# A change to a kernel

A Trainium2 kernel in raw Bass. Each change is traced through the code before it is run; then its result is given, and at the end why.

## The inputs

From the reference program:

~~~python
D_MODEL = 1024
BATCH = 1
SEQ = 256
DEPTH = 1
DEC_BATCH = 1
DEC_SEQ = 64
PAST_LEN = 512
CHUNK = 64
Q_BLOCK = 128
FOX_HD = 64
FOX_HEADS = (D_MODEL // 2) // FOX_HD
FOX_W = FOX_HEADS * FOX_HD
DIFF_HD = 64
DIFF_HEADS = (D_MODEL // 2) // (2 * DIFF_HD)
DIFF_W = DIFF_HEADS * 2 * DIFF_HD
MIX_WIDTH = FOX_W + DIFF_W
OFF_FQ = 0
OFF_FK = OFF_FQ + FOX_W
OFF_FV = OFF_FK + FOX_W
OFF_FF = OFF_FV + FOX_W
OFF_DQ = OFF_FF + FOX_HEADS
OFF_DK = OFF_DQ + DIFF_W
OFF_DV = OFF_DK + DIFF_W
IN_COLS = OFF_DV + DIFF_W
NUM_BUCKETS = 32
MAX_DISTANCE = 128
N_EXPERTS = 32
TOP_K = 4
D_FF = D_MODEL
SWIGLU_LIMIT = 7.0
SWIGLU_ALPHA = 1.702
PLE_DIM = 256
NORM_EPS = 1e-6
SUBLN_EPS = 1e-5
NEG_INF = -1e30
FORGET_BIAS_INIT = 2.0
kernel_name = "fox_diff_hybrid_moe_stream_step"
_drawn_inputs = setup_inputs
def setup_inputs(seed: int = 0) -> dict:
    key = jax.random.key(seed)
    ks = iter(jax.random.split(key, 40))
    f32 = jnp.float32
    def nrm(shape, scale=1.0):
        return jax.random.normal(next(ks), shape, f32) * scale
    inp = {}
    inp["x_prompt"] = nrm((BATCH, SEQ, D_MODEL))
    inp["x_sample"] = nrm((DEC_BATCH, DEC_SEQ, D_MODEL))
    inp["p_prompt"] = nrm((DEPTH, BATCH, SEQ, PLE_DIM))
    inp["p_sample"] = nrm((DEPTH, DEC_BATCH, DEC_SEQ, PLE_DIM))
    inp["cache_fox_k"] = nrm((DEPTH, DEC_BATCH, PAST_LEN, FOX_HEADS, FOX_HD))
    inp["cache_fox_v"] = nrm((DEPTH, DEC_BATCH, PAST_LEN, FOX_HEADS, FOX_HD))
    inp["cache_fox_logf"] = jax.nn.log_sigmoid(FORGET_BIAS_INIT + nrm((DEPTH, DEC_BATCH, PAST_LEN, FOX_HEADS)))
    inp["cache_diff_k"] = nrm((DEPTH, DEC_BATCH, PAST_LEN, DIFF_HEADS, 2, DIFF_HD))
    inp["cache_diff_v"] = nrm((DEPTH, DEC_BATCH, PAST_LEN, DIFF_HEADS, 2 * DIFF_HD))
    inp["g_mix"] = 1.0 + nrm((DEPTH, D_MODEL), 0.02)
    inp["w_in"] = nrm((DEPTH, D_MODEL, IN_COLS), D_MODEL ** -0.5)
    inp["b_forget"] = FORGET_BIAS_INIT + nrm((DEPTH, FOX_HEADS), 0.1)
    inp["diff_lambda"] = nrm((DEPTH, 4, DIFF_HD), 0.1)
    inp["diff_subln_g"] = 1.0 + nrm((DEPTH, 2 * DIFF_HD), 0.02)
    inp["rel_bias_table"] = nrm((NUM_BUCKETS, DIFF_HEADS), 0.1)
    inp["w_o"] = nrm((DEPTH, MIX_WIDTH, D_MODEL), MIX_WIDTH ** -0.5)
    inp["g_ffn"] = 1.0 + nrm((DEPTH, D_MODEL), 0.02)
    inp["w_router"] = nrm((DEPTH, D_MODEL, N_EXPERTS), D_MODEL ** -0.5)
    inp["b_router"] = nrm((DEPTH, N_EXPERTS), 0.01)
    inp["w_gate"] = nrm((DEPTH, N_EXPERTS, D_MODEL, D_FF), D_MODEL ** -0.5)
    inp["b_gate"] = nrm((DEPTH, N_EXPERTS, D_FF), 0.01)
    inp["w_up"] = nrm((DEPTH, N_EXPERTS, D_MODEL, D_FF), D_MODEL ** -0.5)
    inp["b_up"] = nrm((DEPTH, N_EXPERTS, D_FF), 0.01)
    inp["w_down"] = nrm((DEPTH, N_EXPERTS, D_FF, D_MODEL), D_FF ** -0.5)
    inp["b_down"] = nrm((DEPTH, N_EXPERTS, D_MODEL), 0.01)
    inp["g_ple"] = 1.0 + nrm((DEPTH, D_MODEL), 0.02)
    inp["w_ple_gate"] = nrm((DEPTH, D_MODEL, D_MODEL), D_MODEL ** -0.5)
    inp["w_ple_proj"] = nrm((DEPTH, PLE_DIM, D_MODEL), PLE_DIM ** -0.5)
    inp["g_final"] = 1.0 + nrm((D_MODEL,), 0.02)
    return inp
def setup_inputs(seed=0):
    import zlib
    import numpy as np
    out = dict(_drawn_inputs(seed))
    spreads = {}
    factors = {'b_gate': 8.0, 'b_up': 8.0, 'b_down': 8.0, 'g_ple': 44.966, 'g_final': 7.454}
    for name, (base, spread) in spreads.items():
        noise = np.random.default_rng([zlib.crc32(name.encode()), seed]).standard_normal(out[name].shape)
        drawn = base * np.exp(spread * noise) if base else spread * noise
        out[name] = jnp.asarray(drawn.astype(out[name].dtype))
    for name, factor in factors.items():
        out[name] = (out[name] * factor).astype(out[name].dtype)
    return out
~~~

## The kernel

This version passes the check below. Parts that the changes do not touch are left out, as marked.

~~~python
from contextlib import ExitStack
import itertools
import math
import numpy as np
import concourse.bass as bass
from concourse import mybir
F32 = mybir.dt.float32
BF16 = mybir.dt.bfloat16
I32 = mybir.dt.int32
U32 = mybir.dt.uint32
ALU = mybir.AluOpType
ACT = mybir.ActivationFunctionType
AXX = mybir.AxisListType.X
P = 128
D = 1024
DC = D // P
SEQ, DEC, PAST = 256, 64, 512
NTOK = SEQ + DEC
ROWS = [128, 128, 64]
COL = [64, 192, 0]
NT = 3
FH, HD = 8, 64
DH = 4
GW = 512
# ... lines 25 to 30 left out
NE, TOPK = 32, 4
LIMIT, ALPHA = 7.0, 1.702
NB, MAXD = 32, 128
KEYS = PAST + NTOK
SLOTS = 64
RUNS = NTOK // SLOTS
# ... lines 37 to 43 stand in the diff
CHUNK_SLOTS = 8
SC = [(0, 128), (128, 384), (384, 960)]
SW = 960
BC = [(512, 640), (384, 640), (0, 576)]
BW = 640
def t5_ranges():
    nb, me = NB // 2, NB // 4
    rels = list(range(-(PAST + P - 1), P))
    out = []
    for rel in rels:
        n = abs(rel)
        nf = np.float32(max(n, me))
        large = me + int(np.float32(np.log(nf / np.float32(me)) / np.float32(math.log(MAXD / me))) * np.float32(nb - me))
        b = (nb if rel > 0 else 0) + (n if n < me else min(large, nb - 1))
        if out and out[-1][0] == b:
            out[-1][2] = rel
        else:
            out.append([b, rel, rel])
    return out, rels[0]
def build(nc, A, O):
    ctx = ExitStack()
    with ctx:
        def sb(name, shape, dt=F32):
            return ctx.enter_context(nc.sbuf_tensor(name, shape, dt))
        def sem(name):
            return ctx.enter_context(nc.semaphore(name))
        ps = ctx.enter_context(nc.psum_tensor("ps", [P, 8, 512], F32))
        psf = ps[:, :, :].rearrange("p b n -> p (b n)")
        ring = sb("ring", [P, RING, DC * 512])
        early = sb("early", [P, 2, DC * 512])
        X = sb("X", [P, NT, D])
        H = sb("H", [P, NT, D])
        hT = sb("hT", [P, DC, NTOK])
        area = sb("area", [P, 9216])
# ... lines 78 to 97 left out
        def cut(n):
            nonlocal a
            a += n
            return area[:, a - n:a]
        tokT = cut(GW).rearrange("p (c n s) -> p c n s", c=QC, n=2)
        actT = cut(GW).rearrange("p (c n s) -> p c n s", c=QC, n=2)
        tok_rows, gate, sig, up, act, yrow = [cut(GW) for _ in range(6)]
        past_rows = a
        bias32 = area[0:3 * NE, 0:3 * D]
        bparts = cut(3 * D // 2)[0:3 * NE, :].bitcast(BF16).rearrange("p (r n) -> p r n", r=3)
        sel = cut(SLOTS // 2)[0:3 * NE, :].bitcast(BF16)
        ident_e = cut(NE)[0:3 * NE, :]
# ... lines 110 to 118 stand in the diff
        mask = masks[:, TOPK - 1]
        first = cut(COLS)
        mask4 = cut(NT * P).rearrange("p (t n) -> p t n", t=NT)
        pair_of = cut(P)
        thr = cut(1)
        eid = cut(1)
        need = cut(1)
# ... lines 126 to 130 left out
        ident = sb("ident", [P, P])
# ... lines 132 to 148 left out
        mx = sb("mx", [P, 16, NT])
        rs = sb("rs", [P, 16, NT])
        ri = sb("ri", [P, 16, NT])
        cc = sb("cc", [P, DH, NT])
        lam = sb("lam", [P, 4])
# ... lines 154 to 165 stand in the diff
        bvec = ring[0:DH, 2, 3072:3840]
        zvec = ring[0:DH, 1, 0:768]
        squares_of = ring[:, 2, 3072:4096].rearrange("p (t n) -> p t n", t=2)
        chunks = ring[:, 3:5, :].rearrange("p b n -> p (b n)")
        wv = piece(0)
        wout = [piece(3), piece(4)]
        wple = early[:, :, :].rearrange("p b n -> p (b n)").rearrange("p (c n) -> p c n", c=DC)
        ple = ring[:, 0, 0:NT * D].rearrange("p (t n) -> p t n", t=NT)
        wproj = ring[:, 2, 0:2048].rearrange("p (c n) -> p c n", c=2)
        pT = ring[:, 2, 2048:2688].rearrange("p (c n) -> p c n", c=2)
# ... lines 176 to 183 stand in the diff
        x_in, g_in, small_in, kc_in, vc_in, ff_in, tab_in = [sem(n) for n in ("x_in", "g_in", "small_in", "kc_in", "vc_in", "ff_in", "tab_in")]
        bias_in, bias_part, bias_rest, rel_out, rel_rows, rel_in, out_dma = [sem(n) for n in ("bias_in", "bias_part", "bias_rest", "rel_out", "rel_rows", "rel_in", "out_dma")]
        wqk = [sem(f"wqk{i}") for i in range(CHUNK_SLOTS)]
        wv_in, wout_in = sem("wv_in"), sem("wout_in")
        consts = sem("consts")
        logs_out, logs_in = sem("logs_out"), [sem("logs_in0"), sem("logs_in1")]
        dve_seq, act_seq, pool_seq = sem("dve_seq"), sem("act_seq"), sem("pool_seq")
        sumsq, rstd_ok, rows_ok = sem("sumsq"), sem("rstd_ok"), sem("rows_ok")
        gT_ps, gT_sb = sem("gT_ps"), sem("gT_sb")
        hT_ps, hT_sb = sem("hT_ps"), sem("hT_sb")
        kc_ps, kc_sb = sem("kc_ps"), sem("kc_sb")
        ff_ps, zabs, lse, lf_ok = sem("ff_ps"), sem("zabs"), sem("lse"), sem("lf_ok")
        ct_ps, ct_sb = sem("ct_ps"), sem("ct_sb")
        u_ps, u_sb = sem("u_ps"), sem("u_sb")
        kr_ps, kr_sb = sem("kr_ps"), sem("kr_sb")
        s_ps, s_sb, exp_ok, prob_ok = sem("s_ps"), sem("s_sb"), sem("exp_ok"), sem("prob_ok")
        pt_ps, pt_sb, o_ps, o_sb = sem("pt_ps"), sem("pt_sb"), sem("o_ps"), sem("o_sb")
        sub_ss, sub_rstd, mixed_ok = sem("sub_ss"), sem("sub_rstd"), sem("mixed_ok")
        wo_ps, x1_ok = sem("wo_ps"), sem("x1_ok")
# ... lines 203 to 218 stand in the diff
        OFF = {(1, "q"): OFF_D, (1, "k"): OFF_D + GW, (1, "v"): OFF_D + 2 * GW, (0, "q"): 0, (0, "k"): GW, (0, "v"): 2 * GW}
        PRODUCTS = [(1, "q", 0), (1, "k", 0),
                    (1, "q", 1), (1, "k", 1), (1, "v", 0), (1, "v", 1), (1, "v", 2),
                    (1, "q", 2), (1, "k", 2),
# ... lines 223 to 231 left out
        CHUNKS = [i for i, (x, kind, m) in enumerate(PRODUCTS) if kind != "v"]
# ... lines 233 to 254 left out
        def lin(i, m, a=0):
            reg, c = i
            return c * m + a if reg is None else reg * m + (c * m + a)
        def item(i, d=0):
            return (i[0], i[1] + d)
        def gate_bank(t):
# ... lines 261 to 268 stand in the diff
        def _(sp):
            sp.dma_start(X[:, 0:2, :], A["x_prompt"][0].rearrange("(t p) n -> p t n", p=P)).then_inc(x_in, 16)
            sp.dma_start(X[0:DEC, 2, :], A["x_sample"][0]).then_inc(x_in, 16)
            for x, n in enumerate(("cache_fox_k", "cache_diff_k")):
# ... lines 273 to 275 left out
            def load_chunk(k):
                x, kind, m = PRODUCTS[CHUNKS[k]]
                o = OFF[x, kind] + m * P
                sp.dma_start(chunk(k), w_in[:, :, o:o + P]).then_inc(wqk[k % CHUNK_SLOTS], 16)
            def load_values(x):
                sp.dma_start(wv, w_in[:, :, OFF[x, "v"]:OFF[x, "v"] + GW]).then_inc(wv_in, 16)
# ... lines 282 to 288 left out
            def load(e, s):
                src = wexp[s // 2][bass.ds(e, 1), s % 2].rearrange("a p c n -> (a p) c n") if not isinstance(e, int) else wexp[s // 2][e, s % 2]
                sp.dma_start(ring[:, s, :].rearrange("p (c n) -> p c n", c=QC), src).then_inc(wst[s], 16)
            def wait_used(i, s):
                sp.wait_ge(piece_used, lin(i, PPI, s + 1))
            def load_logs(h):
                if h >= 2:
                    sp.wait_ge(s_sb, 2 * DH + h - 1)
                sp.dma_start(logs[:, h % 2, :], cscr[h:h + 1, :].to_broadcast([P, KEYS])).then_inc(logs_in[h % 2], 16)
# ... lines 298 to 310 left out
            for h in range(2):
                sp.dma_start(wout[h], w_o[:, :, h * GW:(h + 1) * GW]).then_inc(wout_in, 16)
# ... lines 313 to 318 left out
            for r, nm in enumerate(("b_gate", "b_up", "b_down")):
                for k in range(3):
                    sp.dma_start(bias32[k * NE:(k + 1) * NE, r * D:(r + 1) * D], A[nm][0]).then_inc(bias_in, 16)
# ... lines 322 to 329 left out
            sp.wait_ge(items_ok, 1)
            n1 = sp.value_load(cnti[0:1, 0:1], min_val=NE - 1, max_val=ITEMS - 1)
# ... lines 332 to 336 left out
            wait_used((n1, 0), 2)
            sp.dma_start(wproj, A["w_ple_proj"][0].rearrange("(c p) n -> p c n", p=P)).then_inc(tail_in[1], 16)
            wait_used((n1, 0), 3)
            sp.dma_start(prow[:, 0:2, :], A["p_prompt"][0, 0].rearrange("(t p) n -> p t n", p=P)).then_inc(tail_in[2], 16)
            sp.dma_start(prow[0:DEC, 2, :], A["p_sample"][0, 0]).then_inc(tail_in[2], 16)
            sp.dma_start(gfin, A["g_final"].rearrange("(a n) -> a n", a=1).to_broadcast([P, D])).then_inc(tail_in[2], 16)
            sp.wait_ge(rows_ok, 3 * NT + 2)
            sp.dma_start(O["y_prompt"][0].rearrange("(t p) n -> p t n", p=P), H[:, 0:2, :]).then_inc(y_out, 16)
            sp.wait_ge(rows_ok, 4 * NT)
            sp.dma_start(O["y_sample"][0], H[0:DEC, 2, :]).then_inc(y_out, 16)
            sp.wait_ge(y_out, 32)
        @block.gpsimd
        def _(pool):
            g = nc.gpsimd
            n = 0
            def link(ins):
                nonlocal n
                n += 1
                ins.then_inc(pool_seq, 1)
                pool.wait_ge(pool_seq, n)
# ... lines 357 to 360 left out
            tri(ident[:, :], 0, P, ALU.is_equal, 0.0).then_inc(consts, 1)
# ... lines 362 to 369 left out
            g.memset(ones[:, :], 1.0).then_inc(consts, 1)
            def power(tile, width, scale, eps, src_sem, src_n, dst_sem):
                pool.wait_ge(src_sem, src_n)
                link(g.tensor_scalar(tile, tile, scale, eps, ALU.mult, ALU.add))
                g.tensor_tensor(tile, tile, half[0:tile.shape[0], 0:width], ALU.pow).then_inc(dst_sem, 1)
            def norm_power(k, t):
                power(ss[0:ROWS[t], k, t:t + 1], 1, 1.0 / D, EPS, sumsq, NT * k + t + 1, rstd_ok)
            pool.wait_ge(consts, 2)
            for t in range(NT):
                norm_power(0, t)
# ... lines 380 to 388 stand in the diff
            pool.wait_ge(rel_out, 16)
            g.dma_start(rscr.rearrange("h p n -> p h n")[:, :, 0:768], rvec.unsqueeze(0).to_broadcast([P, DH, 768])).then_inc(rel_rows, 16)
            pool.wait_ge(rel_rows, 16)
            skew = bass.AP(rscr.tensor, P - 1, [[768, P], [769 * P, DH], [1, BW]])
# ... lines 393 to 407 left out
            for k in (2, 1):
                pool.wait_ge(bias_part, 3 - k)
                v = bias32[0:k * NE, :]
                g.tensor_tensor(v, v, bparts[0:k * NE, :, :].rearrange("p r n -> p (r n)"), ALU.subtract).then_inc(bias_rest, 1)
# ... lines 412 to 418 stand in the diff
                rr = slice(NE * j, NE * (j + 1))
# ... lines 420 to 447 stand in the diff
        @block.scalar
        def _(act_e):
            s = nc.scalar
            n = 0
            def link(ins):
                nonlocal n
                n += 1
                ins.then_inc(act_seq, 1)
                act_e.wait_ge(act_seq, n)
# ... lines 457 to 460 left out
            def squares(k, t):
                r = ROWS[t]
                s.activation(H[0:r, t, :], X[0:r, t, :], ACT.Square, accum_out=ss[0:r, k, t:t + 1]).then_inc(sumsq, 1)
            def evac_T(k, gi):
                for c in range(DC):
                    act_e.wait_ge(hT_ps, DC * k + c + 1)
                    s.activation(hT[:, c, :], ps[:, c, 0:NTOK], ACT.Copy, scale=gT[:, 8 * gi + c:8 * gi + c + 1]).then_inc(hT_sb, 1)
            act_e.wait_ge(x_in, 32)
            for t in range(NT):
                squares(0, t)
            s.dma_start(bf[:, :], A["b_forget"].to_broadcast([P, FH])).then_inc(small_in, 16)
            s.dma_start(dlam, A["diff_lambda"].rearrange("a b c -> a (b c)").to_broadcast([P, 4 * HD])).then_inc(small_in, 16)
            s.dma_start(subg[:, :], A["diff_subln_g"].to_broadcast([P, P])).then_inc(small_in, 16)
            s.dma_start(br[:, :], A["b_router"].to_broadcast([P, NE])).then_inc(small_in, 16)
            s.dma_start(gE[:, :, :], A["g_ffn"][0].rearrange("(h p c) -> p h c", h=2, c=QC)).then_inc(small_in, 16)
            s.dma_start(wr[:, :, :], A["w_router"][0].rearrange("(c p) n -> p c n", p=P)).then_inc(small_in, 16)
            act_e.wait_ge(gT_sb, 1)
            evac_T(0, 0)
            act_e.wait_ge(zabs, 1)
            act_e.wait_ge(consts, 2)
            link(s.activation(z[:, 2, :], z[:, 1, :], ACT.Exp, scale=-1.0))
            s.activation(z[:, 3, :], z[:, 2, :], ACT.Ln, bias=ones[:, 0:1]).then_inc(lse, 1)
            def evac_product(i):
                x, kind, m = PRODUCTS[i]
                act_e.wait_ge(u_ps, i + 1)
# ... lines 486 to 498 left out
            act_e.wait_ge(zabs, 2)
            s.activation(lam[:, 2:4], lam[:, 0:2], ACT.Exp).then_inc(lse, 1)
            def evac_PT(i):
                act_e.wait_ge(pt_ps, i + 1)
                if i >= 2:
                    act_e.wait_ge(o_ps, i - 1)
                s.activation(PTs[:, i % 2, 0:384], ps[:, 4, 0:384], ACT.Copy)
                s.activation(PTs[:, i % 2, 384:640], ps[:, 5, 0:256], ACT.Copy)
                s.activation(PTs[0:64, i % 2, 640:704], ps[0:64, 5, 256:320], ACT.Copy).then_inc(pt_sb, 1)
            def evac_O(i):
                act_e.wait_ge(o_ps, i + 1)
# ... lines 510 to 516 left out
            def exponents(u):
                act_e.wait_ge(s_sb, u + 1)
# ... lines 519 to 541 left out
            for j, c in enumerate((4, 5, 6, 7, 0, 1, 2, 3)):
                act_e.wait_ge(hT_ps, DC + j + 1)
                s.activation(hT[:, c, :], ps[:, c, 0:NTOK], ACT.Copy).then_inc(hT_sb, 1)
            parts = bparts.rearrange("p r n -> p (r n)")
            act_e.wait_ge(bias_in, 16 * 9)
            s.activation(parts, bias32, ACT.Copy).then_inc(bias_part, 1)
            for k in (2, 1):
                act_e.wait_ge(bias_rest, 3 - k)
                s.activation(parts[0:k * NE, :], bias32[0:k * NE, :], ACT.Copy).then_inc(bias_part, 1)
            for t in range(NT):
                act_e.wait_ge(x1_ok, 2 * (t + 1))
                squares(1, t)
# ... lines 554 to 571 stand in the diff
            trip(FIRST)
            act_e.wait_ge(items_ok, 1)
            n1 = act_e.value_load(cnti[0:1, 0:1], min_val=NE - 1, max_val=ITEMS - 1)
            with act_e.Fori(0, n1) as j:
                trip((j, 1))
            act_e.wait_ge(pT_ps, 1)
            s.activation(pT, psf[:, 0:1024].rearrange("p (c n) -> p c n", c=2)[:, :, 0:NTOK], ACT.Copy).then_inc(pT_sb, 1)
            for t in range(NT):
                r = ROWS[t]
                act_e.wait_ge(pj_ps, t + 1)
                s.activation(ple[0:r, t, :], psf[0:r, ple_bank(t) * 512:(ple_bank(t) + 2) * 512], ACT.Copy).then_inc(pj_sb, 1)
            act_e.wait_ge(x2_ok, 1)
            squares(2, 0)
            def evac_tile(t):
                r = ROWS[t]
                act_e.wait_ge(hT_ps, 2 * DC + t + 1)
                for c in range(DC):
                    ins = s.activation(hT[:, c, COL[t]:COL[t] + r], ps[:, 4 + c // 4, (c % 4) * P:(c % 4) * P + r],
                                       ACT.Copy, scale=gT[:, 16 + c:17 + c])
                ins.then_inc(hT_sb, 1)
            evac_tile(0)
            for t in range(1, NT):
                act_e.wait_ge(x2_ok, t + 1)
                squares(2, t)
            for t in range(NT):
                r = ROWS[t]
                for h in range(2):
                    act_e.wait_ge(gt_ps, 2 * t + h + 1)
                    src = ps[0:r, gate_bank(t) + h, :] if t < 2 else down(ps[:, gate_bank(t), :], h)
                    s.activation(tsig[0:r, h * GW:(h + 1) * GW], src, ACT.Sigmoid).then_inc(tg_ok, 1)
                    if h == 0 and t + 1 < NT:
                        evac_tile(t + 1)
                act_e.wait_ge(x3_ok, t + 1)
                squares(3, t)
        @block.tensor
        def _(pe):
            T = nc.tensor
            def mm(out, lhsT, rhs, first, last):
                return T.matmul(out, lhsT, rhs, start=first, stop=last)
            pe.wait_ge(consts, 1)
            pe.wait_ge(g_in, 16 * 3)
            T.transpose(ps[:, 7, 0:24], grow[:, :], ident[0:24, 0:24]).then_inc(gT_ps, 1)
# ... lines 614 to 636 left out
            def cumsums():
                pe.wait_ge(lf_ok, 1)
                pe.wait_ge(consts, 2)
# ... lines 640 to 653 left out
                mm(ps[0:DEC, 6, q + 2 * FH:q + 3 * FH], upto[0:DEC, 0:DEC], LF[0:DEC, 2, :], False, True).then_inc(ct_ps, 1)
            def project(i):
                x, kind, m = PRODUCTS[i]
# ... lines 657 to 679 left out
            def scores(p):
# ... lines 681 to 685 left out
                for t in range(NT):
                    lo, hi = SC[t]
# ... lines 688 to 708 left out
            def values(i):
# ... lines 710 to 722 left out
                mm(ps[0:DEC, b, 2 * P:2 * P + w], PT[0:DEC, 640:704], vnew[x][0:DEC, 2, c0:c0 + w], False, True).then_inc(o_ps, 1)
# ... lines 724 to 803 left out
            for t in range(NT):
                r = ROWS[t]
                last = mm(ps[:, 7, NT * NE:NT * NE + 1], mask4[0:r, t, :], ones[0:r, 0:1], t == 0, t == NT - 1)
            last.then_inc(pos_ps, 1)
            def gather(i):
                pe.wait_ge(pick_ok, lin(i, 1, 1))
# ... lines 810 to 821 stand in the diff
                return last
            def tokens(i):
                pe.wait_ge(rows_sb, lin(i, 1, 1))
                columns_of(tok_rows, TOK_BANK).then_inc(tokT_ps, 1)
            def bias(r, b):
                for n in range(2):
                    mm(down(ps[:, b, :], n), sel, bparts[:, r, n * GW:(n + 1) * GW], True, False)
            def product(i, s, stat, b):
                pe.wait_ge(wst[s], lin(i, 16, 16))
                w = ring[:, s, :].rearrange("p (c n) -> p c n", c=QC)
                for c in range(QC):
                    for n in range(2):
                        last = mm(down(ps[:, b, :], n), stat[:, c, s % 2, :], w[:, c, n * GW:(n + 1) * GW], False, s % 2 == 1 and c == QC - 1)
                last.then_inc(piece_used, 1)
            def trip(i):
                pe.wait_ge(tok_ok, lin(i, 1, 1))
                pe.wait_ge(sel_ok, lin(i, 1, 1))
                bias(0, G_BANK)
# ... lines 840 to 855 stand in the diff
                product(i, 5, actT, Y_BANK)
            def tables():
                pe.wait_ge(pair_ok, 1)
                mm(ps[0:1, TAB_BANK, 128:128 + EXTRA], eid, pairs, True, True)
                mm(ps[:, TAB_BANK, 160:160 + EXTRA], pair_of, pairs, True, True).then_inc(table_ps, 1)
            gather(FIRST)
            pe.wait_ge(need_ok, 1)
            mm(ps[:, TAB_BANK, 100:101], below[:, :], need, True, True)
            mm(ps[0:1, TAB_BANK, 101:102], need, ones[:, 0:1], True, True).then_inc(rank_ps, 1)
# ... lines 865 to 867 left out
            pe.wait_ge(items_ok, 1)
            n1 = pe.value_load(cnti[0:1, 0:1], min_val=NE - 1, max_val=ITEMS - 1)
# ... lines 870 to 880 left out
            def tile_to_T(t):
                r = ROWS[t]
                pe.wait_ge(rows_ok, 2 * NT + t + 1)
                for c in range(DC):
                    last = T.transpose(ps[:, 4 + c // 4, (c % 4) * P:(c % 4) * P + r], H[0:r, t, c * P:(c + 1) * P], ident[0:r, 0:r])
                last.then_inc(hT_ps, 1)
            def project_ple(t):
                r = ROWS[t]
                if t == 2:
                    pe.wait_ge(pj_sb, 1)
                for h in range(2):
# ... lines 892 to 902 stand in the diff
                pe.wait_ge(hT_sb, 2 * DC + t + 1)
                if t == 2:
                    for c in range(DC):
                        for h in range(2):
                            last = mm(down(ps[:, gate_bank(t), :], h), hT[:, c, 0:DEC], wple[:, c, h * GW:(h + 1) * GW], c == 0, c == DC - 1)
                            if c == DC - 1:
                                last.then_inc(gt_ps, 1)
                    continue
                for h in range(2):
                    for c in range(DC):
                        last = mm(ps[0:r, gate_bank(t) + h, :], hT[:, c, COL[t]:COL[t] + r], wple[:, c, h * GW:(h + 1) * GW], c == 0, c == DC - 1)
                    last.then_inc(gt_ps, 1)
                    if h == 0 and t + 1 < NT:
                        tile_to_T(t + 1)
        @block.vector
        def _(dve):
            V = nc.vector
            n = 0
            def link(ins):
                nonlocal n
                n += 1
                ins.then_inc(dve_seq, 1)
                dve.wait_ge(dve_seq, n)
# ... lines 926 to 945 left out
            V.scalar_tensor_tensor(z[:, 1, :], z[:, 0, :], -1.0, z[:, 0, :], ALU.mult, ALU.max).then_inc(zabs, 1)
            dve.wait_ge(lse, 1)
            V.scalar_tensor_tensor(LF[:, :, :].rearrange("p t h -> p (t h)"), z[:, 0, :], 0.0, z[:, 3, :], ALU.min, ALU.subtract).then_inc(lf_ok, 1)
# ... lines 949 to 951 left out
            V.tensor_reduce(lam[:, 0:2], dlam.rearrange("p (a n) -> p a n", a=2)[:, :, 0:64], AXX, ALU.add).then_inc(zabs, 1)
# ... lines 953 to 956 left out
            V.tensor_copy(cq[0:DEC, 2, :], ps[0:DEC, 6, NTOK + 2 * FH:NTOK + 3 * FH]).then_inc(ct_sb, 1)
# ... lines 958 to 1023 left out
            for p in range(PAIRS):
# ... lines 1025 to 1028 left out
                if p == 5:
                    dve.wait_ge(o_sb, DH)
                    for t in range(NT):
# ... lines 1032 to 1034 left out
                        for hh in range(DH):
                            v = H[0:r, t, GW + hh * P:GW + (hh + 1) * P]
                            ins = V.scalar_tensor_tensor(squares_of[0:r, t % 2, hh * P:(hh + 1) * P], v, 1.0, v, ALU.mult, ALU.mult,
                                                         accum_out=ssd[0:r, t, hh:hh + 1])
# ... lines 1039 to 1048 left out
            def add_out(t, h):
# ... lines 1050 to 1052 left out
                V.tensor_tensor(X[0:r, t, h * GW:(h + 1) * GW], src, X[0:r, t, h * GW:(h + 1) * GW], ALU.add).then_inc(x1_ok, 1)
            def normed_T(t):
                r = ROWS[t]
                dve.wait_ge(hn_ps, t + 1)
                V.tensor_tensor(hT[:, :, COL[t]:COL[t] + r], psf[:, 6 * 512:8 * 512].rearrange("p (c n) -> p c n", n=P)[:, :, 0:r],
                                gT[:, 8:16].unsqueeze(2).to_broadcast([P, DC, r]), ALU.mult).then_inc(hn_sb, 1)
            def route(t):
# ... lines 1060 to 1065 left out
                V.tensor_scalar(wsum[0:r, 0, t:t + 1], top[0:r, t, 0:1], -1.0, None, ALU.mult).then_inc(top_ok, 1)
                link(V.tensor_scalar(masks[0:r, 0, t, :], iota_e[0:r, :], topf[0:r, t, 0:1], None, ALU.is_equal))
                for k in range(1, TOPK):
                    ins = V.scalar_tensor_tensor(masks[0:r, k, t, :], iota_e[0:r, :], topf[0:r, t, k:k + 1], masks[0:r, k - 1, t, :], ALU.is_equal, ALU.add)
                    link(ins)
                V.tensor_copy(mask4[0:r, t, :].rearrange("p (j n) -> p j n", n=NE),
                              mask[0:r, t, :].unsqueeze(1).to_broadcast([r, RUNS - 1, NE])).then_inc(mask_ok, 1)
            dve.wait_ge(consts, 3)
            for k in range(3):
# ... lines 1075 to 1081 stand in the diff
            add_out(1, 0)
            normed_T(0)
            add_out(1, 1)
            scaled_rows(1, 1).then_inc(rows_ok, 1)
            route(0)
# ... lines 1087 to 1095 left out
            for t in range(NT):
                r = ROWS[t]
                ins = V.scalar_tensor_tensor(posm[0:r, t, 0:NE], ps[0:r, 7, t * NE:(t + 1) * NE], 1.0, mask[0:r, t, :], ALU.add, ALU.mult)
            link(ins)
            for t in range(NT):
# ... lines 1101 to 1125 stand in the diff
                V.tensor_tensor(tokT, ps[:, TOK_BANK, :].rearrange("p (c n s) -> p c n s", c=QC, n=2), g, ALU.mult).then_inc(tok_ok, 1)
# ... lines 1127 to 1166 stand in the diff
            n0 = n
            with dve.Fori(0, n1) as j:
                trip((j, 1))
            cnt_tail = 0
            def tlink(ins):
                nonlocal cnt_tail
# ... lines 1173 to 1192 stand in the diff
                r = ROWS[t]
                dve.wait_ge(pj_sb, t + 1)
                for h in range(2):
                    dve.wait_ge(tg_ok, 2 * t + h + 1)
                    c = slice(h * GW, (h + 1) * GW)
                    tlink(V.tensor_tensor(tsig[0:r, c], ple[0:r, t, c], tsig[0:r, c], ALU.mult))
# ... lines 1199 to 1221 left out
    arrays, ins, outs = {}, {}, {}
# ... lines 1223 to 1225 left out
        ins[name] = nc.dram_tensor("in_" + name, arr.shape, F32, kind="ExternalInput").ap()
# ... lines 1227 to 1237 left out
~~~

## The check

Each version is built for the chip and then run in the instruction-level simulator with its race detector on. The run must end, and the outputs must be finite and agree with the reference within bounds. A version can fail by a data race, a semaphore race, a deadlock, NaN or inf, wrong values, a read of memory that it has not written, or a refusal by the build. The simulator fills memory that was never written with NaN and refuses most reads of bytes that still belong to an earlier tile. The race detector takes semaphore waits and drains, with what follows from them, as order. Queue order serves between TensorE's matmuls and transposes, except in the row-tile case below; on another engine it does not order a compute instruction's write after an earlier compute instruction's read, whatever the distance. It also counts as data races, when nothing orders them, two engines on one PSUM bank and 32-partition quadrant, reads included; two matmuls from different row tiles of one tiling mode into one bank and quadrant; and two Pool instructions in which different Q7 cores both read or both write the same 16 partitions, the cores being counted from each operand's start partition. A wait on an engine's compute instruction covers its earlier compute instructions. Most reads of SBUF or PSUM bytes last written under another tensor's name are refused, padding included.

## Change 1, to the kernel above

~~~diff
--- before.py
+++ after.py
@@ -37,7 +37,6 @@
 EXTRA = NTOK * TOPK // (SLOTS + 1) + 1
 ITEMS = NE + EXTRA
 COLS = ITEMS + 2
-FAR = 4096
 RING = 6
 PPI = 6
 QC = 4
@@ -110,9 +109,9 @@
         pick = cut(NT * SLOTS).rearrange("p (t n) -> p t n", t=NT)
         iota_s = cut(SLOTS)
         posm = cut(NT * NE).rearrange("p (t n) -> p t n", t=NT)
-        slotv = cut(NT * NE).rearrange("p (t n) -> p t n", t=NT)
-        place = cut(NT * NE).rearrange("p (t n) -> p t n", t=NT)
-        slotc = cut(NT)
+        comb = cut(NT * NE).rearrange("p (t n) -> p t n", t=NT)
+        pickw = cut(NT * P).rearrange("p (t n s) -> p t n s", t=NT, n=2)
+        wT = cut(NTOK)
         iota_e = cut(NE)
         L = cut(NT * NE).rearrange("p (t n) -> p t n", t=NT)
         masks = cut(TOPK * NT * NE).rearrange("p (k t n) -> p k t n", k=TOPK, t=NT)
@@ -154,12 +153,7 @@
         top = sb("top", [P, NT, 8])
         topi = sb("topi", [P, NT, 8], U32)
         topf = sb("topf", [P, NT, 8])
-        w4 = sb("w4", [P, NT, TOPK])
         wsum = sb("wsum", [P, 4, NT])
-        tok4 = sb("tok4", [P, NT])
-        rowtab = sb("rowtab", [P, COLS], U32)
-        rowi = sb("rowi", [P, 1], U32)
-        far = sb("far", [P, 1])
         gE = sb("gE", [P, 2, QC])
         itemtab = sb("itemtab", [1, COLS], I32)
         cnti = sb("cnti", [1, 1], I32)
@@ -176,8 +170,6 @@
         prow = ring[:, 3, 0:768].rearrange("p (t n) -> p t n", t=NT)
         gfin = ring[:, 3, 768:1792]
         tsig = ring[:, 3, 1792:2816]
-        Yg = [v.rearrange("p (k n) -> p k n", n=D) for v in (ring[:, 4, :], ring[:, 5, :], area[:, 0:TOPK * D])]
-        yscr = nc.dram_tensor("expert_rows", [NTOK * TOPK * 2, GW], F32, kind="Internal").ap()
         cscr = nc.dram_tensor("running_logs", [FH, KEYS], F32, kind="Internal").ap()
         rvec = nc.dram_tensor("rel_vector", [DH, 768], F32, kind="Internal").ap()
         rscr = nc.dram_tensor("rel_by_distance", [DH, P, 769], F32, kind="Internal").ap()
@@ -203,16 +195,16 @@
         hn_ps, hn_sb = sem("hn_ps"), sem("hn_sb")
         lg_ps, mask_ok, pos_ps, top_ok, w_exp = sem("lg_ps"), sem("mask_ok"), sem("pos_ps"), sem("top_ok"), sem("w_exp")
         y_out = sem("y_out")
-        items_ok, scatter_turn = sem("items_ok"), sem("scatter_turn")
+        items_ok = sem("items_ok")
         wst = [sem(f"wst{i}") for i in range(RING)]
         piece_used = sem("piece_used")
-        pick_ok, sel_ok, rows_ps, rows_sb, rownum_ok = [sem(n) for n in ("pick_ok", "sel_ok", "rows_ps", "rows_sb", "rownum_ok")]
+        pick_ok, sel_ok, rows_ps, rows_sb = [sem(n) for n in ("pick_ok", "sel_ok", "rows_ps", "rows_sb")]
+        pickw_ok, wT_ps, wT_sb, x_ps, x_add = [sem(n) for n in ("pickw_ok", "wT_ps", "wT_sb", "x_ps", "x_add")]
         tokT_ps, tok_ok, actT_ps, actT_ok = [sem(n) for n in ("tokT_ps", "tok_ok", "actT_ps", "actT_ok")]
         g_sb, sig_ok, up_sb, act_ok = sem("g_sb"), sem("sig_ok"), sem("up_sb"), sem("act_ok")
-        y_sb, rowi_ok, y_dma, yrow_free = sem("y_sb"), sem("rowi_ok"), sem("y_dma"), sem("yrow_free")
+        y_sb = sem("y_sb")
         pair_ok, need_ok, rank_ps, table_ps = sem("pair_ok"), sem("need_ok"), sem("rank_ps"), sem("table_ps")
         tail_in = [sem(f"tail_in{i}") for i in range(3)]
-        yg = [sem(f"yg{i}") for i in range(NT)]
         x2_ok, pT_ps, pT_sb, pj_ps, pj_sb, gt_ps, tg_ok, x3_ok = [sem(n) for n in ("x2_ok", "pT_ps", "pT_sb", "pj_ps", "pj_sb", "gt_ps", "tg_ok", "x3_ok")]
         block = ctx.enter_context(nc.Block())
         OFF_D = OFF_FF + FH
@@ -261,8 +253,10 @@
             return (2, 6, 2)[t]
         def ple_bank(t):
             return (0, 6, 0)[t]
+        def last_bank(t):
+            return (6, 4, 2)[t]
         FIRST = (None, 0)
-        G_BANK, U_BANK, Y_BANK, ROWS_BANK, TOK_BANK, ACT_BANK, TAB_BANK, NUM_BANK = range(8)
+        G_BANK, U_BANK, Y_BANK, ROWS_BANK, TOK_BANK, ACT_BANK, X_BANK, TAB_BANK = range(8)
         def down(tile, n):
             return tile[n * SLOTS:(n + 1) * SLOTS, :]
         @block.sync
@@ -380,9 +374,9 @@
             link(g.memset(zvec, 0.0))
             link(g.memset(bvec, 0.0))
             pool.wait_ge(tab_in, 16)
-            ranges, first = t5_ranges()
+            ranges, lowest = t5_ranges()
             for b, lo, hi in ranges:
-                lo, hi = lo - first, hi - first + 1
+                lo, hi = lo - lowest, hi - lowest + 1
                 last = g.tensor_scalar(bvec[:, lo:hi], zvec[:, lo:hi], tabT[:, b:b + 1], None, ALU.add)
             link(last)
             g.dma_start(rvec[:, :], bvec).then_inc(rel_out, 16)
@@ -412,7 +406,8 @@
             pool.wait_ge(o_sb, NO)
             g.iota(iota_s, [[1, SLOTS]], base=0, channel_multiplier=0, allow_small_or_imprecise_dtypes=True)
             g.iota(iota_e, [[1, NE]], base=0, channel_multiplier=0, allow_small_or_imprecise_dtypes=True)
-            g.iota(tok4[:, :], [[TOPK * P, NT]], base=TOPK - FAR, channel_multiplier=TOPK, allow_small_or_imprecise_dtypes=True)
+            g.memset(pick[:, 2, :], 0.0)
+            g.memset(comb[:, 2, :], 0.0)
             link(g.iota(iota_x, [[1, EXTRA]], base=0, channel_multiplier=0, allow_small_or_imprecise_dtypes=True))
             link(g.iota(tabf[0:1, :], [[1, COLS]], base=0, channel_multiplier=0, allow_small_or_imprecise_dtypes=True))
             for j in range(RUNS - 1):
@@ -420,28 +415,10 @@
                 link(g.memset(thr[rr, :], float(SLOTS * (j + 1))))
                 link(g.memset(pair_of[rr, :], -float(SLOTS * (j + 1))))
                 link(g.iota(eid[rr, :], [[0, 1]], base=0, channel_multiplier=1, allow_small_or_imprecise_dtypes=True))
-            for h in range(2):
-                ins = g.memset(down(far[:, :], h), float(2 * FAR + h))
-            ins.then_inc(consts, 1)
+            g.memset(first, 0.0).then_inc(consts, 1)
             pool.wait_ge(consts, 3)
             for t in range(NT):
                 norm_power(1, t)
-            pool.wait_ge(items_ok, 1)
-            n1 = pool.value_load(cnti[0:1, 0:1], min_val=NE - 1, max_val=ITEMS - 1)
-            pool.sem_inc(yrow_free, 1)
-            with pool.Fori(0, n1 + 1) as i:
-                pool.wait_ge(rowi_ok, i + 1)
-                pool.wait_ge(y_sb, i + 1)
-                pool.sem_inc(scatter_turn, 1)
-                g.indirect_dma_start(out=yscr[:, :], out_offset=bass.IndirectOffsetOnAxis(ap=rowi[:, 0:1], axis=0),
-                                     in_=yrow, in_offset=None, bounds_check=2 * NTOK * TOPK - 1,
-                                     oob_is_err=False).then_inc(y_dma, 16)
-                pool.wait_ge(y_dma, i * 16 + 16)
-                pool.sem_inc(yrow_free, 1)
-            for t in range(NT):
-                r = ROWS[t]
-                g.dma_start(Yg[t][0:r, :, :],
-                            yscr[2 * t * P * TOPK:2 * (t * P + r) * TOPK, :].rearrange("(p k h) n -> p k (h n)", k=TOPK, h=2)).then_inc(yg[t], 16)
             for k in (2, 3):
                 for t in range(NT):
                     norm_power(k, t)
@@ -554,18 +531,18 @@
             for t in range(NT):
                 r = ROWS[t]
                 act_e.wait_ge(top_ok, t + 1)
-                s.activation(w4[0:r, t, :], top[0:r, t, 0:TOPK], ACT.Exp, bias=wsum[0:r, 0, t:t + 1],
-                             accum_out=wsum[0:r, 1, t:t + 1]).then_inc(w_exp, 1)
+                s.activation(comb[0:r, t, :], L[0:r, t, :], ACT.Exp, bias=wsum[0:r, 0, t:t + 1]).then_inc(w_exp, 1)
             def token_rows(i):
                 act_e.wait_ge(rows_ps, lin(i, 1, 1))
                 s.activation(tok_rows, ps[:, ROWS_BANK, :], ACT.Copy).then_inc(rows_sb, 1)
             def trip(i):
                 act_e.wait_ge(g_sb, lin(i, 1, 1))
                 s.activation(sig, gate, ACT.Sigmoid, scale=ALPHA).then_inc(sig_ok, 1)
+                act_e.wait_ge(wT_ps, lin(i, 1, 1))
+                s.activation(wT, ps[:, TOK_BANK, 0:NTOK], ACT.Copy).then_inc(wT_sb, 1)
                 token_rows(item(i, 1))
                 act_e.wait_ge(actT_ps, lin(i, 1, 1))
                 s.activation(actT.rearrange("p c n s -> p (c n s)"), ps[:, ACT_BANK, :], ACT.Copy).then_inc(actT_ok, 1)
-                act_e.wait_ge(yrow_free, lin(i, 1, 1))
                 act_e.wait_ge(piece_used, lin(i, PPI, 6))
                 s.activation(yrow, ps[:, Y_BANK, :], ACT.Copy).then_inc(y_sb, 1)
             token_rows(FIRST)
@@ -810,12 +787,24 @@
                 for t in range(NT):
                     r = ROWS[t]
                     for n in range(2):
-                        mm(down(ps[:, ROWS_BANK, :], n), pick[0:r, t, :], H[0:r, t, n * GW:(n + 1) * GW], t == 0, t == NT - 1)
+                        last = mm(down(ps[:, ROWS_BANK, :], n), pick[0:r, t, :], H[0:r, t, n * GW:(n + 1) * GW], t == 0, t == NT - 1)
+                last.then_inc(rows_ps, 1)
+            def slot_weights(i):
+                pe.wait_ge(pickw_ok, lin(i, 1, 1))
                 for t in range(NT):
                     r = ROWS[t]
-                    for n in range(2):
-                        last = mm(down(ps[:, NUM_BANK, 0:1], n), pick[0:r, t, :], slotc[0:r, t:t + 1], t == 0, t == NT - 1)
-                last.then_inc(rows_ps, 1)
+                    last = T.transpose(ps[:, TOK_BANK, COL[t]:COL[t] + r], pickw[0:r, t, :, :].rearrange("p n s -> p (n s)"), ident[0:r, 0:r])
+                last.then_inc(wT_ps, 1)
+            def give_back(t, b):
+                r = ROWS[t]
+                for n in range(2):
+                    last = mm(ps[0:r, b + n, :], down(wT, n)[:, COL[t]:COL[t] + r], down(yrow, n), True, True)
+                last.then_inc(x_ps, 1)
+            def give_back_before(i, t):
+                if i is not FIRST:
+                    pe.wait_ge(y_sb, lin(i, 1))
+                    pe.wait_ge(x_add, lin(item(i, -1), NT, t + 1))
+                    give_back(t, X_BANK)
             def columns_of(rows, b):
                 for c in range(QC):
                     last = T.transpose(ps[:, b, c * P:(c + 1) * P], rows[:, c::QC], ident[:, :])
@@ -840,16 +829,19 @@
                 product(i, 0, tokT, G_BANK)
                 if i is FIRST:
                     tables()
+                give_back_before(i, 0)
                 product(i, 1, tokT, G_BANK)
+                give_back_before(i, 1)
                 bias(1, U_BANK)
                 product(i, 2, tokT, U_BANK)
+                give_back_before(i, 2)
                 product(i, 3, tokT, U_BANK)
-                if i is not FIRST:
-                    pe.wait_ge(y_sb, lin(i, 1))
                 bias(2, Y_BANK)
+                slot_weights(i)
                 gather(item(i, 1))
                 pe.wait_ge(act_ok, lin(i, 1, 1))
                 columns_of(act, ACT_BANK).then_inc(actT_ps, 1)
+                pe.wait_ge(wT_sb, lin(i, 1, 1))
                 tokens(item(i, 1))
                 pe.wait_ge(actT_ok, lin(i, 1, 1))
                 product(i, 4, actT, Y_BANK)
@@ -892,11 +884,20 @@
                     for c in range(2):
                         last = mm(ps[0:r, ple_bank(t) + h, :], pT[:, c, COL[t]:COL[t] + r], wproj[:, c, h * GW:(h + 1) * GW], c == 0, c == 1)
                 last.then_inc(pj_ps, 1)
-            pe.wait_ge(y_sb, n1 + 1)
-            pe.wait_ge(rownum_ok, n1 + 2)
-            for t in range(NT):
-                project_ple(t)
+            for t in range(NT):
+                if t == 0:
+                    pe.wait_ge(y_sb, n1 + 1)
+                    pe.wait_ge(x_add, n1 * NT + 1)
+                if t == 1:
+                    pe.wait_ge(tok_ok, n1 + 2)
+                give_back(t, last_bank(t))
+            project_ple(0)
+            pe.wait_ge(x2_ok, 1)
+            project_ple(1)
+            pe.wait_ge(x2_ok, 2)
             tile_to_T(0)
+            project_ple(2)
+            pe.wait_ge(x2_ok, 3)
             pe.wait_ge(pj_sb, NT)
             for t in range(NT):
                 r = ROWS[t]
@@ -1075,7 +1076,7 @@
                 rr = slice(k * NE, (k + 1) * NE)
                 ins = V.tensor_copy(ident_e[rr, :], ident[rr, rr])
             link(ins)
-            V.memset(first, 0.0)
+            dve.sem_inc(x_add, 1)
             add_out(0, 0)
             add_out(0, 1)
             scaled_rows(1, 0).then_inc(rows_ok, 1)
@@ -1101,25 +1102,25 @@
                 r = ROWS[t]
                 ins = V.tensor_scalar(posm[0:r, t, 0:NE], posm[0:r, t, 0:NE], -1.0, None, ALU.add)
             link(ins)
-            for t in range(NT):
-                r = ROWS[t]
-                ins = V.tensor_reduce(place[0:r, t, :], masks[0:r, :, t, :].rearrange("p k e -> p e k"), AXX, ALU.add)
-            link(ins)
-            for t in range(NT):
-                r = ROWS[t]
-                ins = V.tensor_scalar(slotv[0:r, t, 0:NE], place[0:r, t, :], -1.0, tok4[0:r, t:t + 1], ALU.mult, ALU.add)
-            link(ins)
             def picks(i, e):
                 for t in range(NT):
                     r = ROWS[t]
-                    V.tensor_scalar(pick[0:r, t, :], iota_s[0:r, :], posm[0:r, t, bass.ds(e, 1)], first[0:r, bass.ds(lin(i, 1), 1)],
-                                    ALU.subtract, ALU.is_equal)
-                V.tensor_copy(slotc, slotv[:, :, bass.ds(e, 1)].rearrange("p t a -> p (t a)")).then_inc(pick_ok, 1)
+                    ins = V.tensor_scalar(pick[0:r, t, :], iota_s[0:r, :], posm[0:r, t, bass.ds(e, 1)], first[0:r, bass.ds(lin(i, 1), 1)],
+                                          ALU.subtract, ALU.is_equal)
+                ins.then_inc(pick_ok, 1)
+            def weighted_picks(i, e):
+                dve.wait_ge(pick_ok, lin(i, 1, 1))
+                V.tensor_tensor(pickw, pick.unsqueeze(2).to_broadcast([P, NT, 2, SLOTS]),
+                                comb[:, :, bass.ds(e, 1)].unsqueeze(3).to_broadcast([P, NT, 2, SLOTS]), ALU.mult).then_inc(pickw_ok, 1)
+            def add_before(i, t):
+                if i is not FIRST:
+                    dve.wait_ge(x_ps, lin(item(i, -1), NT, t + 1))
+                    add_rows(t, X_BANK).then_inc(x_add, 1)
+            def add_rows(t, b):
+                r = ROWS[t]
+                return V.tensor_tensor(X[0:r, t, :], psf[0:r, b * 512:(b + 2) * 512], X[0:r, t, :], ALU.add)
             def selected(e):
                 V.tensor_copy(sel, ident_e[:, bass.ds(e, 1)].to_broadcast([3 * NE, SLOTS])).then_inc(sel_ok, 1)
-            def row_table(i):
-                dve.wait_ge(rows_ps, lin(i, 1, 1))
-                V.tensor_scalar(rowtab[:, bass.ds(lin(i, 1), 1)], ps[:, NUM_BANK, 0:1], 2.0, far[:, 0:1], ALU.mult, ALU.add).then_inc(rownum_ok, 1)
             def token_columns(i):
                 dve.wait_ge(tokT_ps, lin(i, 1, 1))
                 g = gE[:, :, :].rearrange("p h c -> p c h").unsqueeze(3).to_broadcast([P, QC, 2, SLOTS])
@@ -1127,40 +1128,48 @@
             def expert_of(i):
                 return i[1] if i[0] is None else dve.value_load(itemtab[0:1, bass.ds(lin(i, 1), 1)], min_val=0, max_val=NE - 1)
             def trip(i):
+                add_before(i, 0)
                 dve.wait_ge(piece_used, lin(i, PPI, 2))
                 V.tensor_scalar(gate, ps[:, G_BANK, :], LIMIT, None, ALU.min).then_inc(g_sb, 1)
+                add_before(i, 1)
                 dve.wait_ge(sig_ok, lin(i, 1, 1))
                 V.tensor_tensor(gate, gate, sig, ALU.mult)
+                add_before(i, 2)
                 dve.wait_ge(piece_used, lin(i, PPI, 4))
                 V.tensor_scalar(up, ps[:, U_BANK, :], LIMIT, -LIMIT, ALU.min, ALU.max).then_inc(up_sb, 1)
                 dve.wait_ge(up_sb, lin(i, 1, 1))
                 V.scalar_tensor_tensor(act, up, 1.0, gate, ALU.add, ALU.mult).then_inc(act_ok, 1)
-                row_table(item(i, 1))
+                dve.wait_ge(wT_ps, lin(i, 1, 1))
+                weighted_picks(item(i, 1), expert_of(item(i, 1)))
+                dve.wait_ge(pickw_ok, lin(i, 1, 2))
+                dve.wait_ge(rows_ps, lin(i, 1, 2))
                 picks(item(i, 2), expert_of(item(i, 2)))
                 selected(expert_of(item(i, 1)))
                 token_columns(item(i, 1))
-                dve.wait_ge(yrow_free, lin(i, 1, 1))
-                V.tensor_copy(rowi[:, 0:1], rowtab[:, bass.ds(lin(i, 1), 1)]).then_inc(rowi_ok, 1)
             selected(0)
             picks(FIRST, 0)
-            row_table(FIRST)
-            picks(item(FIRST, 1), 1)
             dve.wait_ge(rank_ps, 1)
             link(V.tensor_copy(rank, ps[:, TAB_BANK, 100:101]))
             link(V.tensor_scalar(cnti[0:1, 0:1], ps[0:1, TAB_BANK, 101:102], float(NE - 1), None, ALU.add))
             V.tensor_scalar(pairs, iota_x, rank, need, ALU.is_equal, ALU.mult).then_inc(pair_ok, 1)
             token_columns(FIRST)
+            for t in range(NT):
+                r = ROWS[t]
+                dve.wait_ge(w_exp, t + 1)
+                link(V.scalar_tensor_tensor(comb[0:r, t, :], comb[0:r, t, :], 1.0, mask[0:r, t, :], ALU.mult, ALU.mult,
+                                            accum_out=wsum[0:r, 1, t:t + 1]))
+                link(V.reciprocal(wsum[0:r, 2, t:t + 1], wsum[0:r, 1, t:t + 1]))
+                ins = V.tensor_scalar(comb[0:r, t, :], comb[0:r, t, :], wsum[0:r, 2, t:t + 1], None, ALU.mult)
+            link(ins)
+            weighted_picks(FIRST, 0)
+            dve.wait_ge(pickw_ok, 1)
+            dve.wait_ge(rows_ps, 1)
+            picks(item(FIRST, 1), 1)
             dve.wait_ge(table_ps, 1)
             link(V.tensor_copy(tabf[0:1, NE:NE + EXTRA], ps[0:1, TAB_BANK, 128:128 + EXTRA]))
             link(V.memset(tabf[0:1, NE + EXTRA:COLS], 0.0))
             V.tensor_copy(first[:, NE:NE + EXTRA], ps[:, TAB_BANK, 160:160 + EXTRA])
             V.tensor_copy(itemtab[0:1, :], tabf[0:1, :]).then_inc(items_ok, 1)
-            for t in range(NT):
-                r = ROWS[t]
-                dve.wait_ge(w_exp, t + 1)
-                link(V.reciprocal(wsum[0:r, 2, t:t + 1], wsum[0:r, 1, t:t + 1]))
-                ins = V.tensor_scalar(w4[0:r, t, :], w4[0:r, t, :], wsum[0:r, 2, t:t + 1], None, ALU.mult)
-            link(ins)
             trip(FIRST)
             dve.wait_ge(items_ok, 1)
             n1 = dve.value_load(cnti[0:1, 0:1], min_val=NE - 1, max_val=ITEMS - 1)
@@ -1173,20 +1182,14 @@
                 cnt_tail += 1
                 ins.then_inc(dve_seq, 1)
                 dve.wait_ge(dve_seq, n0 + cnt_tail)
-            def combine(t):
-                r = ROWS[t]
-                dve.wait_ge(yg[t], 16)
-                for k in range(TOPK):
-                    ins = V.scalar_tensor_tensor(X[0:r, t, :], Yg[t][0:r, k, :], w4[0:r, t, k:k + 1], X[0:r, t, :], ALU.mult, ALU.add)
-                    if k < TOPK - 1:
-                        tlink(ins)
-                ins.then_inc(x2_ok, 1)
             def close(t):
                 r = ROWS[t]
                 dve.wait_ge(rstd_ok, 3 * NT + t + 1)
                 V.scalar_tensor_tensor(H[0:r, t, :], X[0:r, t, :], ss[0:r, 3, t:t + 1], gfin[0:r, :], ALU.mult, ALU.mult).then_inc(rows_ok, 1)
             for t in range(NT):
-                combine(t)
+                dve.wait_ge(x_ps, n1 * NT + t + 1)
+                add_rows(t, last_bank(t)).then_inc(x2_ok, 1)
+            for t in range(NT):
                 scaled_rows(2, t).then_inc(rows_ok, 1)
             dve.wait_ge(tail_in[2], 48)
             for t in range(NT):
~~~

### Trace

1. The diff, in order.
   - `FAR` goes. `slotv`, `place`, `slotc` give way to `comb` (96 columns), `pickw` (384) and `wT` (320) in `area`.
   - `w4`, `tok4`, `rowtab`, `rowi`, `far`, `Yg` and `yscr` go.
   - Semaphores: `scatter_turn`, `rownum_ok`, `rowi_ok`, `y_dma`, `yrow_free`, `yg` leave; `pickw_ok`, `wT_ps`, `wT_sb`, `x_ps`, `x_add` arrive.
   - `last_bank` is (6, 4, 2). Banks are now G0 U1 Y2 ROWS3 TOK4 ACT5 X6 TAB7.
   - Pool: zeroes `pick[:, 2]`, `comb[:, 2]`, `first`; the scatter and gather DMAs go.
   - ACT: exp goes into `comb`; each trip copies `wT`.
   - PE: `slot_weights`, `give_back`, new waits, and a reordered tail of `project_ple`, `tile_to_T` and `give_back`.
   - DVE: `sem_inc(x_add, 1)`, `weighted_picks`, `add_before`, `comb` normalisation, and a new tail.

2. Space and first writes. The visible cuts are 8*512 = 4096, then 1536+32+32 = 5696, then 192+64+96+96+384+320 = 6848, then 32+96+384+54+384+128+3 = 7929 columns, against 9216. Some cuts are left out; net growth is 605 columns. `weighted_picks` reads `pick` and `comb` on all 128 partitions, and tile 2 has only 64 valid rows. `g.memset(pick[:, 2, :], 0.0)` and `g.memset(comb[:, 2, :], 0.0)` precede linked instructions and the third `consts` increment, which DVE waits for before routing. ACT's write of `comb` follows `top_ok`, later still. Written before read.

3. Does bank 7 hold both positions and tables in conflict? Position sums use columns 0 to 96. PE writes column 100 after `pick_ok` 1 and `need_ok` 1, and `pick_ok` covers the earlier DVE reads. `tables()` waits `pair_ok`, which follows the DVE read of column 100. The first loop `give_back` into banks 6 and 7 needs `y_sb` 1, which needs `act_ok` 1, issued after DVE's table reads. Ordered.

4. Counts for `x_ps` and `x_add`. `x_add` starts at 1. Trip 1: `give_back_before` waits for 1, 2, 3; DVE's three adds wait `x_ps` 1, 2, 3 and raise `x_add` to 2, 3, 4. Trip 5: waits 13, 14, 15. Last trip n1: waits 3*n1-2 to 3*n1, leaving 3*n1+1, exactly what the tail waits for. DVE's add 0 stands before `piece_used` 6i+2, and PE issues give-back 0 before product 1, so neither blocks. X read-after-write between trips goes through `x_add`, PE, then `x_ps`.

5. Does `pick` or `pickw` get overwritten early? Trip i waits `wT_ps` i+1 before writing `pickw` for i+1, then `pickw_ok` i+2 and `rows_ps` i+2 before `picks(item(i, 2))`. PE's `gather(item(i, 1))` needs `pick_ok` i+2, supplied one trip earlier. For trip 0 the preamble supplies 2. Both readers are fenced.

6. `wT` and `yrow`. ACT writes `wT` after `wT_ps` i+1, which PE issues after the give-backs of item i-1. `yrow` is written after `piece_used` 6i+6, later again. `tokens(item(i, 1))` waits `wT_sb` before bank 4 is overwritten. The removed Y-bank wait is covered by `y_sb` >= i inside `give_back_before`.

7. Row tiles. `give_back` uses K=64 halves: n=0 at partitions 0-63 into bank b, n=1 at 64-127 into b+1. In the tail, n=1 of tile 2 writes bank 3, where the gather's K=64 matmul used row tile 0. PE waited `rows_sb` in `tokens`, which ACT raised after `rows_ps`, so that pair is ordered. Banks 6/7 always take the same half each.

8. Tail banks. Tile 0 to banks 6, 7 after `x_add`; tile 1 to 4, 5 after `tok_ok` n1+2; tile 2 to 2, 3 after `y_sb` and `rows_sb`. `project_ple(1)` on 6/7 waits `x2_ok` 1; `tile_to_T(0)` on 4/5 waits `x2_ok` 2. No bank conflict appears.

9. Does the new order on PE let each engine advance? The PE queue is now `project_ple(0)`, `x2_ok` 1, `project_ple(1)`, `x2_ok` 2, `tile_to_T(0)`, then `project_ple(2)`. Each `project_ple` adds 1 to `pj_ps`, so `pj_ps` is 2 when `tile_to_T(0)` begins. That function waits `rows_ok` >= 2*3+0+1 = 7. Norms 0 and 1 supply 6; the seventh is DVE's `scaled_rows(2, 0).then_inc(rows_ok, 1)`.

10. What does the seventh need? The body of `scaled_rows` is left out, but norm 2's scale comes from Pool: `norm_power(2, 0)` waits `sumsq` >= 3*2+0+1 = 7 before raising `rstd_ok`. That `sumsq` increment is ACT's `squares(2, 0)`. ACT's tail, untouched by the diff, runs:
    `for t in range(NT): act_e.wait_ge(pj_ps, t + 1)` with a copy to `ple`, and only then `act_e.wait_ge(x2_ok, 1)` and `squares(2, 0)`.
    At t=2 it waits `pj_ps` >= 3.

11. Following the cycle with values: ACT copies tiles 0 and 1, then stands at `pj_ps` 3 with the value 2. `sumsq` stays 6, Pool stands at 7, `rstd_ok` stays 6, DVE cannot produce the scaled rows of norm 2, and `rows_ok` stays 6. PE stands in `tile_to_T(0)` at 7, with `project_ple(2)` behind it in its queue. Could another increment raise `pj_ps`? Only `last.then_inc(pj_ps, 1)` in `project_ple` does. Could `rows_ok` reach 7 otherwise? The later `close` increments stand behind these DVE rows. In the old order all three `project_ple` calls preceded `tile_to_T(0)`, so ACT could pass; now the cycle is closed.

12. Weighing. The trips themselves look ordered, with legal operands and matching counts. The tail holds a cycle PE -> DVE -> Pool -> ACT -> PE that depends on no timing. The only unseen link is the `rstd_ok` wait in `scaled_rows`, which any correct use of norm 2's scale requires. The forecast is a run that stops in the tail, with all expert trips complete.

Verdict before the run: it deadlocks (chance of passing: 3 in 100).

### Result

The version deadlocked.

~~~text
DeadlockException: Deadlock detected!
simulate(): machine quiescent with 64 timeline(s) still parked — deadlock:
  core 0 I-1948: parked on SemWait { wait: SyncWait { sync_type: semaphore, id: 133, ant_name: Some("rows_ok"), wait_mode: sem_ge_imm, wait_value: Some(7), wait_reg: None }, receive_overhead_ns: 29 }
  core 0 I-249: parked on SemWait { wait: SyncWait { sync_type: semaphore, id: 133, ant_name: Some("rows_ok"), wait_mode: sem_ge_imm, wait_value: Some(11), wait_reg: None }, receive_overhead_ns: 0 }
  core 0 I-2782: parked on SemWait { wait: SyncWait { sync_type: semaphore, id: 132, ant_name: Some("rstd_ok"), wait_mode: sem_ge_imm, wait_value: Some(7), wait_reg: None }, receive_overhead_ns: 7 }
~~~

## Trying a fix

Steps 9 to 11 found this fault: `rows_ok` 7 is the wait of `tile_to_T(0)`, `rstd_ok` 7 that of `scaled_rows(2, 0)`, and `rows_ok` 11 only the output DMA behind them. `project_ple(2)` has to be issued before `tile_to_T(0)`.

~~~diff
--- before.py
+++ after.py
@@ -896,6 +896,6 @@
             project_ple(1)
             pe.wait_ge(x2_ok, 2)
+            project_ple(2)
             tile_to_T(0)
-            project_ple(2)
             pe.wait_ge(x2_ok, 3)
             pe.wait_ge(pj_sb, NT)
~~~

`project_ple(2)` waits only for `pj_sb` 1, which ACT raises after `project_ple(0)`, and it writes banks 0 and 1, which no give-back uses. ACT then reaches `squares(2, 0)` and the chain to `rows_ok` 7 runs. Banks 4 and 5 stay fenced by `x2_ok` 2, banks 2 and 3 by `x2_ok` 3. The risk left is a race in the tail or a wrong value in the trips that the deadlock hid; their counts hold when recounted. Chance of passing: 84 in 100.

The patched version passed the check.

The run confirms that the new order breaks the cycle and that the trips' counts hold in the simulator; the patched version was not run on a chip. The patch cures the fault and gives up issuing `tile_to_T(0)` ahead of `project_ple(2)`. That `rstd_ok` 7 belongs to `scaled_rows(2, 0)` is likely, since that body is left out. An alternative is to put ACT's `squares(2, 0)` before its wait for the third `pj_ps`.

## Why change 1 failed

Each queue stops at its own wait, so an increment written behind that wait cannot help to satisfy it. The cycle is read from the code. In the starting kernel all three `project_ple` calls preceded `tile_to_T(0)`, so the unchanged scalar loop could finish. These are real semaphore waits in a timing-independent cycle, so a chip would hang too (not run there).

The trace in hindsight. Steps 9 to 11 decided it, and they hold. The sums recount: 7929 columns from the visible cuts, growth 605, `x_add` at the end 3*n1+1. Step 10 inferred the `rstd_ok` wait from the left-out body of `scaled_rows`; the message likely confirms it with I-2782. The space total in step 2 omits unseen cuts, as that step says. The patched version passed with the parts of steps 3 to 8 unchanged, which supports their findings of no conflict.

To carry over. When a change moves one call of a producer loop behind another wait on its queue, check the untouched consumer loop on the other engine: if it drains all the calls before doing work that the wait depends on, write out the semaphore values round the cycle.
